# A change to a kernel

A Trainium2 kernel in raw Bass. Each change is traced through the code before it is run; then its result is given, and at the end why.

## The inputs

From the reference program:

~~~python
D_MODEL = 1024
BATCH = 1
SEQ = 512
DEPTH = 2
GROUP_WIDTH = D_MODEL // 4
N_GROUP_HEADS = 4
HEAD_DIM = GROUP_WIDTH // N_GROUP_HEADS
SC_KERNEL = 3
CF_KERNEL = 31
FFN_KERNEL = 3
MOBA_BLOCK = 256
MOBA_TOPK = 3
QUERY_BLOCK = 128
ROPE_THETA = 500000.0
ROPE_DIM = HEAD_DIM // 4
MLA_Q_RANK = 3 * GROUP_WIDTH // 2
MLA_KV_RANK = GROUP_WIDTH // 2
MLA_NOPE_DIM = HEAD_DIM
MLA_ROPE_DIM = HEAD_DIM // 2
MLA_V_DIM = HEAD_DIM
D_FF = ((8 * D_MODEL // 3 + 127) // 128) * 128
EPS = 1e-6
NEG = -1e30
SC_COLS = 3 * GROUP_WIDTH
CF_COLS = 2 * GROUP_WIDTH
MOBA_COLS = 3 * GROUP_WIDTH
MLA_COLS = MLA_Q_RANK + MLA_KV_RANK + MLA_ROPE_DIM
IN_COLS = SC_COLS + CF_COLS + MOBA_COLS + MLA_COLS
SPLITS = (SC_COLS, SC_COLS + CF_COLS, SC_COLS + CF_COLS + MOBA_COLS)
MIX_WIDTH = 4 * GROUP_WIDTH
kernel_name = "hybrid_parallel_conv_moba_mla_block"
_drawn_inputs = setup_inputs
def setup_inputs(seed: int = 0) -> dict:
    key = jax.random.key(seed)
    ks = jax.random.split(key, 20)
    f32 = jnp.float32
    def nrm(k, shape, scale):
        return jax.random.normal(k, shape, f32) * scale
    def gain(k, shape):
        return 1.0 + 0.02 * jax.random.normal(k, shape, f32)
    L = DEPTH
    return {
        "x": jax.random.normal(ks[0], (BATCH, SEQ, D_MODEL), f32),
        "norm_mix_pre": gain(ks[1], (L, D_MODEL)),
        "norm_mix_post": gain(ks[2], (L, D_MODEL)),
        "norm_ffn_pre": gain(ks[3], (L, D_MODEL)),
        "norm_ffn_post": gain(ks[4], (L, D_MODEL)),
        "w_in": nrm(ks[5], (L, D_MODEL, IN_COLS), D_MODEL ** -0.5),
        "conv_a": nrm(ks[6], (L, SC_KERNEL, GROUP_WIDTH), SC_KERNEL ** -0.5),
        "conv_b": nrm(ks[7], (L, CF_KERNEL, GROUP_WIDTH), CF_KERNEL ** -0.5),
        "conv_b_bias": nrm(ks[8], (L, GROUP_WIDTH), 0.01),
        "ln_b_gain": gain(ks[9], (L, GROUP_WIDTH)),
        "ln_b_bias": nrm(ks[10], (L, GROUP_WIDTH), 0.01),
        "mla_q_norm": gain(ks[11], (L, MLA_Q_RANK)),
        "mla_kv_norm": gain(ks[12], (L, MLA_KV_RANK)),
        "w_uq": nrm(ks[13], (L, MLA_Q_RANK, N_GROUP_HEADS * (MLA_NOPE_DIM + MLA_ROPE_DIM)), MLA_Q_RANK ** -0.5),
        "w_ukv": nrm(ks[14], (L, MLA_KV_RANK, N_GROUP_HEADS * (MLA_NOPE_DIM + MLA_V_DIM)), MLA_KV_RANK ** -0.5),
        "w_out": nrm(ks[15], (L, MIX_WIDTH, D_MODEL), MIX_WIDTH ** -0.5),
        "w_ffn_up": nrm(ks[16], (L, D_MODEL, 2 * D_FF), D_MODEL ** -0.5),
        "conv_ffn": nrm(ks[17], (L, FFN_KERNEL, 2 * D_FF), FFN_KERNEL ** -0.5),
        "w_ffn_down": nrm(ks[18], (L, D_FF, D_MODEL), D_FF ** -0.5),
    }
def setup_inputs(seed=0):
    import zlib
    import numpy as np
    out = dict(_drawn_inputs(seed))
    spreads = {}
    factors = {'norm_ffn_post': 3.274,
     'conv_b_bias': 4.33,
     'ln_b_gain': 10.462,
     'ln_b_bias': 35.045,
     'mla_q_norm': 8.0,
     'mla_kv_norm': 8.0}
    for name, (base, spread) in spreads.items():
        noise = np.random.default_rng([zlib.crc32(name.encode()), seed]).standard_normal(out[name].shape)
        drawn = base * np.exp(spread * noise) if base else spread * noise
        out[name] = __import__('jax').numpy.asarray(drawn.astype(out[name].dtype))
    for name, factor in factors.items():
        out[name] = (out[name] * factor).astype(out[name].dtype)
    return out
~~~

## The kernel

This version passes the check below. Parts that the changes do not touch are left out, as marked.

~~~python
import concourse.bass as bass
from concourse import mybir
from contextlib import ExitStack
P = 128
T = 512
TC = T // P
D = 1024
KD = D // P
HALF = D // 2
DEPTH = 2
GW = 256
HEADS = 4
DH = 64
MLA_ROPE = 32
MLA_QK = DH + MLA_ROPE
Q_RANK, KV_RANK = 384, 128
D_FF = 2816
NF = D_FF // P
EPS = 1e-6
MASKED = -1e30
MOBA_SCALE = DH ** -0.5
MLA_SCALE = MLA_QK ** -0.5
CF_TAPS, SC_TAPS, FFN_TAPS = 31, 3, 3
SC0 = 0
CF0 = 3 * GW
MB0 = CF0 + 2 * GW
ML0 = MB0 + 3 * GW
KR0 = ML0 + Q_RANK + KV_RANK
SMALL = []
# ... lines 30 to 34 left out
NSMALL = _at
VC = {n: a for n, a, _ in SMALL}
VC["conv_ffn"] = NSMALL
NVEC = NSMALL + FFN_TAPS * 2 * NF
HALFROWS = NVEC // 2
W_IN_COLS = ([CF0 + GW, CF0, CF0 + GW + P, CF0 + P]
             + [MB0, MB0 + GW, MB0 + P, MB0 + GW + P]
             + [None, None]
             + [ML0 + Q_RANK, KR0 - DH]
             + [ML0, ML0 + P, ML0 + 2 * P]
             + [SC0 + 2 * GW, SC0, SC0 + GW, SC0 + 2 * GW + P, SC0 + P, SC0 + GW + P])
U_VAL = 8
U_KR = 11
U_UKV, U_UR, U_UQ = 21, 22, 23
U_OUT = 24
U_UP = U_OUT + 2 * KD
U_DOWN = U_UP + 2 * NF
NU = U_DOWN + 2 * NF
RAW, SPLIT = 3, 4
LEAD = 3
assert NU % SPLIT == 0
G_CF, G_QK, G_V, G_CKV, G_KR, G_CQ, G_SC = 0, 4, 8, 10, 11, 12, 15
G_MK, G_MV, G_MR, G_MQ, G_PV = 21, 23, 25, 26, 28
G_UP = 36
NG = G_UP + 2 * NF
STAT, SCORE0, PT_BANKS = 4, 5, (2, 3)
RING = (0, 1, 2, 3, 5, 6)
CF_BANK = 7
LATENT_BANKS = (5, 3, 6, 7, 0, 1, 2)
PV_BANKS = (0, 1, 7)
UP_BANKS = (4, 5, 6, 7)
MIX, FFN = 0, 1
def bank_of(g):
    if g < G_MK:
        return RING[g % len(RING)]
    if g < G_PV:
        return LATENT_BANKS[g - G_MK]
    if g < G_UP:
        return PV_BANKS[(g - G_PV) % 3]
    return UP_BANKS[(g - G_UP) % 4]
def bank_user(g):
    if bank_of(g) == CF_BANK:
        return None
    return max(u for u in range(g) if bank_of(u) == bank_of(g))
def y_bank(stage, c):
    return (4 + 2 * c) % 8 if stage == MIX else 2 * c
EVENTS = ["ckv", "cq", "ln"]
SQUARES = dict(ckv=1, cq=3, ln=2)
WIDTH = dict(ckv=KV_RANK, cq=Q_RANK, ln=GW)
NEV = len(EVENTS)
NSQ = sum(SQUARES.values())
NADD = NSQ - NEV
def squares_before(ev):
    return sum(SQUARES[e] for e in EVENTS[:EVENTS.index(ev)])
def adds_before(ev):
    return sum(SQUARES[e] - 1 for e in EVENTS[:EVENTS.index(ev)])
RMS_ORDER = [("y", 0), ("y", 1), ("x", 0), ("x", 1), ("y", 2), ("y", 3), ("x", 2), ("x", 3)]
def rms_no(l, stage, what, c):
    if l < 0:
        return c
    if (l, stage) == (DEPTH - 1, FFN):
        return TC + l * 16 + 8 + c
    return TC + l * 16 + stage * 8 + RMS_ORDER.index((what, c))
CF_VECTOR = {3: 2, 4: 1, 5: 1, 6: 1, 7: 1, 8: 4, 9: 4, 10: 4, 11: 2, 12: 4, 13: 4, 14: 3}
CF_SCALAR = {3: 1, **{g: 3 for g in range(4, 14)}}
assert sum(CF_VECTOR.values()) == CF_TAPS and sum(CF_SCALAR.values()) == CF_TAPS
N_ATT = 2 * HEADS * TC
NPROB = 3
TRAIL = 3
VALUES_AFTER = (3, 5, 6)
ATT_TAIL = TRAIL + 5
def hybrid_trunk_kernel(nc, inp, rope_tables, out):
# ... lines 107 to 109 left out
    ALU = mybir.AluOpType
    ACT = mybir.ActivationFunctionType
    def fp(ap):
        return ap.bitcast(f32)
    with ExitStack() as ctx:
        def sem(name):
            return ctx.enter_context(nc.semaphore(name))
        at = [-(-nc.sbuf_base // 32) * 32]
        def place(name, shape, dt, offset=None, width=4):
            size = width
            for n in shape[1:]:
                size *= n
            if offset is None:
                offset = at[0]
                at[0] += -(-size // 32) * 32
            return nc.alloc_sbuf_tensor_at(name, shape, dt, offset=offset)
        x = place("x", [P, TC, D], f32)
        xn = place("xn", [P, KD, 2, T], f32r)
        slots_at = at[0]
        hid = place("hid", [P, NF, 2, T], f32r)
        SLOT = 2 * T * 4
        raw = place("raw", [P, RAW, 8 * P], f32)
        wsp = place("wsp", [P, SPLIT, 2, 8 * P], f32r)
        ident = place("ident", [P, P], f32)
# ... lines 134 to 160 left out
        Y_SLOT = dict(a=0, b=2, c=4, d=6)
        QM, KM, VM, VL, CQN, CKVN, PT = 8, 10, 12, 14, 16, 19, 16
        def slot(n):
            return slots_at + n * SLOT
        vm = hid[:, VM:VM + 2, :, :].rearrange("p a b t -> p (a b t)").rearrange("p (s c d) -> p s c d", s=2, c=TC)
# ... lines 166 to 170 left out
        def pt_of(h, c, s):
            tile = pt_early if c < 2 else pt_late
            return tile[:, h % 2, s, 0:c + 1, (c % 2) * P:(c % 2 + 1) * P]
        cf_u = place("cf_u", [P, 2, T + CF_TAPS - 1], f32, slot(VL))
        sc_w = place("sc_w", [P, T], f32, slot(VL) + 5120)
        rot = place("rot", [P, 2, T], f32, slot(Y_SLOT["d"]))
        shuf = place("shuf", [P, T], f32, slot(Y_SLOT["d"] + 1))
        cf_th = place("cf_th", [P, 2, T], f32, slot(Y_SLOT["c"]))
        kr = place("kr", [P, 2, T], f32r, slot(Y_SLOT["c"] + 1))
        ml_rot = place("ml_rot", [P, T], f32, slot(Y_SLOT["d"]))
        ml_shuf = place("ml_shuf", [P, T], f32, slot(Y_SLOT["d"]) + 4 * T)
        ml_rope = place("ml_rope", [P, 2, T], f32r, slot(Y_SLOT["d"] + 1))
        cf_tmp = place("cf_tmp", [P, 2, T], f32, slot(CQN + 2))
        lat = place("lat", [P, 4, T], f32, slot(20))
# ... lines 185 to 188 left out
        ps = ctx.enter_context(nc.psum_tensor("ps", [P, 8, T], f32))
# ... lines 190 to 208 left out
        group_done = sem("group_done")
# ... lines 210 to 239 left out
        vm_hi = sem("vm_hi")
        vm_ready = sem("vm_ready")
        vl_hi = sem("vl_hi")
        vl_ready = sem("vl_ready")
        lat_in = sem("lat_in")
        lat_norm = sem("lat_norm")
        lat_hi = sem("lat_hi")
        lat_ready = sem("lat_ready")
        kr_taken = sem("kr_taken")
        kr_done = sem("kr_done")
        kr_hi = sem("kr_hi")
        kr_lo = sem("kr_lo")
        kr_placed = sem("kr_placed")
        keys_moved = sem("keys_moved")
        queries_moved = sem("queries_moved")
# ... lines 255 to 273 left out
        tanh_done = sem("tanh_done")
        f_done = sem("f_done")
        f_hi = sem("f_hi")
        f_ready = sem("f_ready")
        stored = sem("stored")
        def weight_source(l, u):
            if u in (U_VAL, U_VAL + 1):
                r0 = (u - U_VAL) * 4 * P
                v = inp["w_in"][l, r0:r0 + 4 * P, MB0 + 2 * GW:MB0 + 3 * GW]
                return v.rearrange("(k p) n -> p k n", p=P), 4, 2 * P
            if u < U_UKV:
                n = P if u != U_KR else MLA_QK
                v = inp["w_in"][l, :, W_IN_COLS[u]:W_IN_COLS[u] + n]
                return v.rearrange("(k p) n -> p k n", p=P), KD, n
            if u == U_UKV:
                return inp["w_ukv"][l, :, :].rearrange("(k p) n -> p k n", p=P), 1, 2 * GW
            if u < U_OUT:
                c0, n = (GW, P) if u == U_UR else (0, GW)
                return inp["w_uq"][l, :, c0:c0 + n].rearrange("(k p) n -> p k n", p=P), 3, n
            if u < U_UP:
                k = (u - U_OUT) % KD
                return inp["w_out"][l, k * P:(k + 1) * P, :].rearrange("(k p) n -> p k n", p=P), 1, D
            if u < U_DOWN:
                j = u - U_UP
                c0 = (j % 2) * D_FF + (j // 2) * P
                return inp["w_ffn_up"][l, :, c0:c0 + P].rearrange("(k p) n -> p k n", p=P), KD, P
            k = (u - U_DOWN) % NF
            return inp["w_ffn_down"][l, k * P:(k + 1) * P, :].rearrange("(k p) n -> p k n", p=P), 1, D
        def unit_shape(u):
            if u in (U_VAL, U_VAL + 1):
                return 4, 2 * P
            if u == U_KR:
                return KD, MLA_QK
            if u == U_UKV:
                return 1, 2 * GW
            if u in (U_UR, U_UQ):
                return 3, P if u == U_UR else GW
            return (KD, P) if u < U_OUT or U_UP <= u < U_DOWN else (1, D)
        ROWS = 2 * (KD - 1) + 2 * (NF - 1)
        def released(l, u):
            if u < U_UKV:
                return group_done, l * NG + (u + 1 if u != U_VAL else u + 2)
            if u < U_OUT:
                return group_done, l * NG + (G_MR, G_MQ, G_PV)[u - U_UKV]
            if u < U_UP:
                half, k = divmod(u - U_OUT, KD)
                if k == KD - 1:
                    return y_done, l * 2 * TC + 2 * half + 2
                return row_done, l * ROWS + half * (KD - 1) + k + 1
            if u < U_DOWN:
                return group_done, l * NG + G_UP + u - U_UP + 1
            half, k = divmod(u - U_DOWN, NF)
            if k == NF - 1:
                return y_done, l * 2 * TC + TC + 2 * half + 2
            return row_done, l * ROWS + 2 * (KD - 1) + half * (NF - 1) + k + 1
        def weights(u):
            nk, n = unit_shape(u)
            return wsp[:, u % SPLIT, :, 0:nk * n].rearrange("p s (k n) -> p s k n", n=n)
        def split_hi(act, l, u):
            l, u = l + u // NU, u % NU
            if l == DEPTH:
                return
            nk, n = unit_shape(u)
            r, turn = (l * NU + u) % RAW, (l * NU + u) // RAW
            act.wait_ge(raw_in[r], 16 * (turn + 1))
            if l * NU + u >= SPLIT:
                s, count = released(*divmod(l * NU + u - SPLIT, NU))
                act.wait_ge(s, count)
            act.activation(wsp[:, u % SPLIT, 0, 0:nk * n], raw[:, r, 0:nk * n], ACT.Copy).then_inc(hi_done, 1)
        def split_lo(eng, l, u):
            l, u = l + u // NU, u % NU
            if l == DEPTH:
                return
            nk, n = unit_shape(u)
            eng.wait_ge(hi_done, l * NU + u + 1)
            eng.tensor_tensor(wsp[:, u % SPLIT, 1, 0:nk * n], raw[:, (l * NU + u) % RAW, 0:nk * n],
                              fp(wsp[:, u % SPLIT, 0, 0:nk * n]), ALU.subtract).then_inc(lo_done, 1)
        def col(l, name, c=0):
            a = VC[name] + c
            return vec_all[:, l, a:a + 1]
        def xn_at(c, q, s):
            return xn[:, 4 * q:4 * q + 4, s, c * P:(c + 1) * P]
        def xt_at(stage, c, q):
            return ps[:, y_bank(stage, c) + q, :].rearrange("p (k t) -> p k t", t=P)
        def norm_no(l, stage):
            return 2 * l + stage + 1
        block = ctx.enter_context(nc.Block())
        @block.sync
        def _(sp):
            x_v = inp["x"][0, :, :].rearrange("(c p) f -> p c f", p=P)
            def load_x(c):
                sp.dma_start(x[:, c, :], x_v[:, c, :]).then_inc(x_in[c], 16)
            def load(l, u):
                if l * NU + u >= RAW:
                    sp.wait_ge(lo_done, l * NU + u - RAW + 1)
                src, nk, n = weight_source(l, u)
                r = (l * NU + u) % RAW
                dst = raw[:, r, 0:nk * n].rearrange("p (k n) -> p k n", n=n)
                sp.dma_start(dst, src).then_inc(raw_in[r], 16)
            def load_gain(stage, i, name, l):
                sp.dma_start(gains[stage][:, i, :], inp[name][l, :].partition_broadcast(P)).then_inc(gain_in, 16)
            def place_heads(l):
                sp.wait_ge(group_done, l * NG + G_MK)
                sp.wait_ge(kr_lo, l + 1)
                for h in (1, 3):
                    sp.dma_start(fp(ml_k[h][DH:MLA_QK, :, :]), fp(kr[DH:MLA_QK, :, :])).then_inc(kr_placed, 16)
                sp.wait_ge(kn_ready, l * 2 + 2)
                for h in (1, 3):
                    sp.dma_start(fp(ml_k[h][0:DH, :, :]), fp(ml_k[h - 1][DH:P, :, :])).then_inc(keys_moved, 16)
                sp.wait_ge(qn_ready, l * 2 + 2)
                for h in (1, 3):
                    sp.dma_start(fp(ml_q[h][0:DH, :, :]), fp(ml_q[h - 1][DH:P, :, :])).then_inc(queries_moved, 16)
                sp.wait_ge(keys_moved, (l + 1) * 32)
                for h in (0, 2):
                    sp.dma_start(fp(ml_k[h][DH:MLA_QK, :, :]), fp(kr[DH:MLA_QK, :, :])).then_inc(kr_placed, 16)
                sp.wait_ge(rope_ready, l + 1)
                sp.wait_ge(queries_moved, (l + 1) * 32)
                for h in range(HEADS):
                    r0 = MLA_ROPE * h
                    sp.dma_start(fp(ml_q[h][DH:MLA_QK, :, :]), fp(ml_rope[r0:r0 + MLA_ROPE, :, :])).then_inc(rope_placed, 16)
            load_x(0)
            load_x(1)
# ... lines 396 to 402 left out
            for l in range(DEPTH):
                for u in range(NU):
# ... lines 405 to 413 left out
                    if u == U_DOWN + NF + 5:
                        sp.wait_ge(row_done, l * ROWS + 2 * (KD - 1) + NF - 1 + 2)
                        load_gain(FFN, 0, "norm_ffn_post", l)
                        if l + 1 < DEPTH:
# ... lines 418 to 424 left out
        def _(pe):
            def product(dst, a, b, start, stop):
                pe.matmul(dst, a[0], b[0], start=start, stop=False, skip_group_check=True)
                pe.matmul(dst, a[0], b[1], start=False, stop=False, skip_group_check=True)
                return pe.matmul(dst, a[1], b[0], start=False, stop=stop, skip_group_check=True)
            def pair(tile, rows_=slice(0, P)):
                return tile[rows_, 0, :], tile[rows_, 1, :]
            def weights_ready(l, u):
                pe.wait_ge(lo_done, l * NU + u + 1)
            def dense(u, bank, rhs, m=P, c0=0, cols=slice(0, T)):
                w = weights(u)
                nk = len(rhs)
                for k in range(nk):
                    last = product(ps[0:m, bank, cols], (w[:, 0, k, c0:c0 + m], w[:, 1, k, c0:c0 + m]), rhs[k],
                                   k == 0, k == nk - 1)
                return last
            x_pairs = [pair(xn[:, k]) for k in range(KD)]
            def bank_free(l, g):
                if g < G_QK:
                    s, count = (cf_tanh if g % 2 == 0 else glu_done), l * 2 + g // 2 + 1
                elif g < G_V:
                    s, count = qk_taken, l * 4 + g - G_QK + 1
                elif g < G_CKV:
                    s, count = vm_ready, l * 2 + g - G_V + 1
                elif g == G_CKV:
                    s, count = lat_in, l * 4 + 1
                elif g == G_KR:
                    s, count = kr_taken, l + 1
                elif g < G_SC:
                    s, count = lat_in, l * 4 + g - G_CQ + 2
                elif g < G_MK:
                    c, kind = divmod(g - G_SC, 3)
                    s, count = (sc_gate, sc_prod, sc_val)[kind], l * 2 + c + 1
                elif g < G_MV:
                    s, count = kn_ready, l * 2 + g - G_MK + 1
                elif g < G_MR:
                    s, count = vl_ready, l * 2 + g - G_MV + 1
                elif g == G_MR:
                    s, count = q_taken, l + 1
                elif g < G_PV:
                    s, count = qn_ready, l * 2 + g - G_MQ + 1
                elif g < G_UP:
                    s, count = pv_ready, l * 2 * HEADS + g - G_PV + 1
                else:
                    s, count = taps_done, l * 2 * NF + g - G_UP + 1
                pe.wait_ge(s, count)
            def bank_taken_over(l, g):
                user = bank_user(g)
                if user is not None:
                    bank_free(l, user)
            def transposes_x(n, stage, c):
                pe.wait_ge(xs_done, n * TC + c + 1)
                for q in range(2):
                    for i in range(4):
                        k = 4 * q + i
                        last = pe.transpose(xt_at(stage, c, q)[:, i, :], xs[:, c % 2, k * P:(k + 1) * P], ident[:, :])
                    last.then_inc(xt_done, 1)
            def first_groups(l, n, stage, u0, g0):
                for half in range(2):
                    cols = slice(half * 2 * P, (half + 1) * 2 * P)
                    pe.wait_ge(xl_done, n * 2 * TC + 4 * half + 4)
                    for j in range(4):
                        weights_ready(l, u0 + j)
                        last = dense(u0 + j, bank_of(g0 + j), [(a[:, cols], b[:, cols]) for a, b in x_pairs], cols=cols)
                        if half:
                            last.then_inc(group_done, 1)
                        elif j >= 2:
                            if n == 0:
                                pe.wait_ge(vec_set, DEPTH)
                            transposes_x(n, stage, j)
            def row_product(l, u, k, nk, stage, half):
                weights_ready(l, u)
                w = weights(u)
# ... lines 498 to 507 left out
            def stat(ev, l):
                n = SQUARES[ev]
                if n > 1:
                    pe.wait_ge(add_done, l * NADD + adds_before(ev) + n - 1)
                else:
                    pe.wait_ge(sq_done, l * NSQ + squares_before(ev) + n)
                if ev == "cq":
                    pe.wait_ge(lat_norm, l * 4 + 1)
                elif ev == "ln":
                    pe.wait_ge(cf_cent, l * 2 + 2)
                for c in range(TC):
                    last = pe.matmul(ps[:, STAT, c:c + 1], sq[:, 0, c * P:(c + 1) * P], ones[:, 0:1],
                                     start=True, stop=True)
                last.then_inc(stat_done, 1)
            def spread(ev, l):
                pe.wait_ge(rstd_done, l * NEV + EVENTS.index(ev) + 1)
                for c in range(TC):
                    last = pe.matmul(ps[:, STAT, c * P:(c + 1) * P], rstd[:, c:c + 1].to_broadcast([P, P]),
                                     ident[:, :], start=True, stop=True)
                last.then_inc(spread_done, 1)
# ... lines 528 to 533 left out
                last.then_inc(vt_done, 1)
            transposes_x(0, FFN, 0)
            transposes_x(0, FFN, 1)
            for l in range(DEPTH):
                first_groups(l, 2 * l, FFN, 0, 0)
                for g in range(4, G_MK):
                    if g >= len(RING):
                        bank_taken_over(l, g)
                    if g in (G_V, G_V + 1):
                        weights_ready(l, U_VAL + 1)
                        for h in range(2):
                            c = 2 * (g - G_V) + h
                            for k in range(KD):
                                w = weights(U_VAL + k // 4)
                                xk = [xn[:, k, s, c * P:(c + 1) * P] for s in range(2)]
                                last = product(ps[:, bank_of(g), h * GW:(h + 1) * GW], xk,
                                               (w[:, 0, k % 4, :], w[:, 1, k % 4, :]), k == 0, k == KD - 1)
                    else:
                        weights_ready(l, g)
                        last = dense(g, bank_of(g), x_pairs, m=MLA_QK if g == G_KR else P)
                    last.then_inc(group_done, 1)
                    if g == 13:
                        stat("ckv", l)
                    if g == 15:
                        spread("ckv", l)
                    if g == 17:
# ... lines 560 to 571 left out
                for i in range(2):
                    g = G_MK + i
                    bank_taken_over(l, g)
                    dense(U_UKV, bank_of(g), [pair(hid[:, CKVN])], c0=i * P).then_inc(group_done, 1)
                wkv = weights(U_UKV)
                for half in range(2):
                    g = G_MV + half
                    bank_taken_over(l, g)
                    for j in range(2):
                        c = 2 * half + j
                        last = product(ps[:, bank_of(g), j * GW:(j + 1) * GW],
                                       [hid[:, CKVN, s, c * P:(c + 1) * P] for s in range(2)],
                                       [wkv[:, s, 0, GW:2 * GW] for s in range(2)], True, True)
                    last.then_inc(group_done, 1)
                pe.wait_ge(lat_ready, l * 4 + 4)
                latents = [pair(hid[:, CQN + j]) for j in range(3)]
                weights_ready(l, U_UR)
                bank_taken_over(l, G_MR)
                dense(U_UR, bank_of(G_MR), latents).then_inc(group_done, 1)
                weights_ready(l, U_UQ)
                for i in range(2):
                    g = G_MQ + i
                    bank_taken_over(l, g)
                    dense(U_UQ, bank_of(g), latents, c0=i * P).then_inc(group_done, 1)
                    if i == 0:
                        stat("ln", l)
# ... lines 598 to 619 left out
                def transposes(t):
                    c = t % TC
                    pe.wait_ge(prob_done, l * N_ATT + t + 1)
                    if t >= 2:
                        pe.wait_ge(pt_ready, l * N_ATT + t - 1)
                    else:
                        bank_free(l, (G_MQ + 1, G_MK + 1)[t])
                    for kc in range(c + 1):
                        last = pe.transpose(ps[:, PT_BANKS[t % 2], kc * P:(kc + 1) * P],
                                            prob[:, t % NPROB, kc * P:(kc + 1) * P], ident[:, :])
                    last.then_inc(pt_done, 1)
# ... lines 631 to 699 left out
            def sums(ev, l):
                for k in range(1, SQUARES[ev]):
                    pool.wait_ge(sq_done, l * NSQ + squares_before(ev) + k + 1)
                    if k > 1:
                        pool.wait_ge(add_done, l * NADD + adds_before(ev) + k - 1)
                    pool.tensor_tensor(sq[:, 0, :], sq[:, 0, :], sq[:, 1, :], ALU.add).then_inc(add_done, 1)
            def rsqrt(ev, l):
                pool.wait_ge(var_done, l * NEV + EVENTS.index(ev) + 1)
                pool.tensor_tensor(rstd[:, :], var[:, :], power[:, :], ALU.pow).then_inc(rstd_done, 1)
            def token_rsqrt(n):
                i = n % 16
                pool.wait_ge(rms_var, n + 1)
                pool.tensor_tensor(rms_r[:, i:i + 1], rms_v[:, i:i + 1], power[:, 0:1], ALU.pow).then_inc(rms_rstd, 1)
# ... lines 713 to 749 left out
        def _(dve):
            class Steps:
                n = 0
                def mark(self, ins):
                    ins.then_inc(v_step, 1)
                    self.n += 1
                def wait(self):
                    dve.wait_ge(v_step, self.n)
            st = Steps()
            def own(s, count):
                dve.wait_ge(s, count)
            def group_ready(g, l):
                dve.wait_ge(group_done, l * NG + g + 1)
            def token_var(n):
                i = n % 16
                dve.wait_ge(ssq_done, n + 1)
                dve.tensor_scalar(rms_v[:, i:i + 1], ssq[:, i:i + 1], 1.0 / D, EPS, ALU.mult, ALU.add)\
                   .then_inc(rms_var, 1)
            def token_scale(n):
                dve.wait_ge(rms_rstd, n + 1)
                return rms_r[:, n % 16:n % 16 + 1]
            def update(l, stage, c):
                n = l * 2 * TC + stage * TC + c
                r = token_scale(rms_no(l, stage, "y", c))
                b = y_bank(stage, c)
                if n:
                    own(x_done, n)
                dve.scalar_tensor_tensor(yt[:, :, :], ps[:, b:b + 2, :], r,
                                         gains[stage][:, 0, :].rearrange("p (b f) -> p b f", f=HALF),
                                         ALU.mult, ALU.mult).then_inc(yt_done, 1)
                own(yt_done, n + 1)
                dve.tensor_tensor(x[:, c, :], x[:, c, :], yt[:, :, :].rearrange("p b f -> p (b f)"), ALU.add)\
                   .then_inc(x_done, 1)
            def normed(l, stage, c):
                n = norm_no(l, stage)
                r = token_scale(rms_no(l, stage, "x", c))
                if n * TC + c >= 2:
                    dve.wait_ge(xt_done, (n * TC + c - 2) * 2 + 2)
                dve.scalar_tensor_tensor(xs[:, c % 2, :], x[:, c, :], r, gains[stage][:, 1, :], ALU.mult, ALU.mult)\
                   .then_inc(xs_done, 1)
            def normed_lo(l, stage, c):
                n = norm_no(l, stage)
                for q in range(2):
                    dve.wait_ge(xh_done, (n * TC + c) * 2 + q + 1)
                    dve.tensor_tensor(xn_at(c, q, 1), xt_at(stage, c, q), fp(xn_at(c, q, 0)), ALU.subtract)\
                       .then_inc(xl_done, 1)
            def vectors(l):
                dve.wait_ge(vt_done, l + 1)
                st.mark(dve.tensor_copy(vec_all[:, l, :], ps[:, 5 + l, 0:NVEC]))
                st.wait()
                a = VC["conv_b"]
                dve.tensor_scalar(vec_all[:, l, a:a + 2 * CF_TAPS], ps[:, 5 + l, a:a + 2 * CF_TAPS], 0.5, None,
                                  ALU.mult).then_inc(vec_set, 1)
            def start(c):
                return rms_no(-1, FFN, "x", c)
# ... lines 805 to 822 left out
            normed_lo(-1, FFN, 3)
            def event_var(ev, l):
                dve.wait_ge(stat_done, l * NEV + EVENTS.index(ev) + 1)
                dve.tensor_scalar(var[:, :], ps[:, STAT, 0:TC], 1.0 / WIDTH[ev], EPS, ALU.mult, ALU.add)\
                   .then_inc(var_done, 1)
            def scale_ready(ev, l):
                dve.wait_ge(spread_done, l * NEV + EVENTS.index(ev) + 1)
            for l in range(DEPTH):
                own(vec_set, l + 1)
                dve.memset(cf_u[:, :, 0:CF_TAPS - 1], 0.0)
                st.mark(dve.memset(sc_u[:, 0:SC_TAPS - 1], 0.0))
                def rotate(e, shuf_, table, half, rows_, g, taken, count):
                    mask = [(j + half) % (2 * half) if j < 2 * half else j for j in range(32)]
                    src = ps[rows_, bank_of(g), :]
                    dve.tensor_tensor(e, src, table[rows_, 0, :], ALU.mult)
                    dve.stream_shuffle(shuf_, src, mask).then_inc(taken, 1)
                    own(taken, count)
                    st.mark(dve.tensor_tensor(shuf_, shuf_, table[rows_, 1, :], ALU.mult))
                    st.wait()
                    return dve.tensor_tensor(e, e, shuf_, ALU.add)
                def rot_lo(n):
                    dve.wait_ge(rot_hi, l * 5 + n + 1)
                    dst, e = hid[:, (QM, KM, QM + 1, KM + 1)[n]], rot[:, n % 2, :]
                    dve.tensor_tensor(dst[:, 1, :], e, fp(dst[:, 0, :]), ALU.subtract).then_inc(qk_ready, 1)
                def group_a_lo(c):
                    dve.wait_ge(y_hi, l * 4 + c + 1)
                    dst = hid[:, Y_SLOT["a"] + c]
                    dve.tensor_tensor(dst[:, 1, :], sc_w[:, :], fp(dst[:, 0, :]), ALU.subtract).then_inc(y_ready, 1)
                cf_j = 0
                for g in range(G_MK):
                    if g >= 1:
                        split_lo(dve, l, g + LEAD)
                    if g == G_V + 1:
                        rot_lo(3)
                    if G_V < g <= G_V + 2:
                        i = g - 1 - G_V
                        dve.wait_ge(vm_hi, l * 2 + i + 1)
                        dve.tensor_tensor(vm[:, 1, 2 * i:2 * i + 2, :],
                                          ps[:, bank_of(g - 1), :].rearrange("p (c d) -> p c d", c=2),
                                          fp(vm[:, 0, 2 * i:2 * i + 2, :]), ALU.subtract).then_inc(vm_ready, 1)
                    if g == G_KR + 2:
                        dve.wait_ge(kr_hi, l + 1)
                        dve.tensor_tensor(kr[DH:MLA_QK, 1, :], rot[DH:MLA_QK, 0, :], fp(kr[DH:MLA_QK, 0, :]),
                                          ALU.subtract).then_inc(kr_lo, 1)
                    if g in (14, 18):
                        event_var("ckv" if g == 14 else "cq", l)
                    if g == 16:
                        scale_ready("ckv", l)
                        dve.tensor_tensor(lat[:, 3, :], lat[:, 3, :], ps[:, STAT, :], ALU.mult).then_inc(lat_norm, 1)
                    if g == 18:
                        dve.wait_ge(lat_hi, l * 4 + 1)
# ... lines 874 to 974 left out
                def head_rows(h):
                    return slice(DH * (h % 2), DH * (h % 2) + DH)
# ... lines 977 to 1056 left out
                def taps(p, half):
                    j = 2 * p + half
                    cc = c_v if half else c_g
                    bank = bank_of(G_UP + j)
                    dve.wait_ge(tap_done, l * 2 * NF + j + 1)
                    st.mark(dve.scalar_tensor_tensor(cc[:, 1:T], ps[:, bank, 0:T - 1],
                                                     col(l, "conv_ffn", 2 * NF + half * NF + p), cc[:, 1:T],
                                                     ALU.mult, ALU.add))
                    st.wait()
                    dve.scalar_tensor_tensor(cc[:, 2:T], ps[:, bank, 0:T - 2], col(l, "conv_ffn", half * NF + p),
                                             cc[:, 2:T], ALU.mult, ALU.add).then_inc(taps_done, 1)
                def hidden_lo(p):
                    dve.wait_ge(f_hi, l * NF + p + 1)
                    dve.tensor_tensor(hid[:, p, 1, :], c_v[:, :], fp(hid[:, p, 0, :]), ALU.subtract)\
                       .then_inc(f_ready, 1)
# ... lines 1072 to 1124 left out
        def _(act):
# ... lines 1126 to 1129 left out
            def square_x(n, c):
                i = n % 16
                if n:
                    act.wait_ge(ssq_done, n)
                act.activation(junk[:, :], x[:, c, :], ACT.Square, accum_out=ssq[:, i:i + 1]).then_inc(ssq_done, 1)
            def square_y(l, stage, c):
                n = rms_no(l, stage, "y", c)
                i = n % 16
                b = y_bank(stage, c)
                act.wait_ge(ssq_done, n)
                act.wait_ge(y_done, l * 2 * TC + stage * TC + c + 1)
                act.activation(junk[:, :].rearrange("p (b f) -> p b f", f=HALF), ps[:, b:b + 2, :], ACT.Square,
                               accum_out=ssq[:, i:i + 1]).then_inc(ssq_done, 1)
            def square_new(l, stage, c):
                act.wait_ge(x_done, l * 2 * TC + stage * TC + c + 1)
                square_x(rms_no(l, stage, "x", c), c)
            def normed_hi(l, stage, c):
                n = norm_no(l, stage)
                for q in range(2):
                    act.wait_ge(xt_done, (n * TC + c) * 2 + q + 1)
                    act.activation(xn_at(c, q, 0), xt_at(stage, c, q), ACT.Copy).then_inc(xh_done, 1)
            def square(ev, k, src, l):
                if k == 0:
                    if l or EVENTS.index(ev):
                        act.wait_ge(stat_done, l * NEV + EVENTS.index(ev))
                elif k >= 2:
                    act.wait_ge(add_done, l * NADD + adds_before(ev) + k - 1)
                act.activation(sq[:, min(k, 1), :], src, ACT.Square).then_inc(sq_done, 1)
            def group_ready(g, l):
                act.wait_ge(group_done, l * NG + g + 1)
            for c in range(2):
                act.wait_ge(x_in[c], 16)
# ... lines 1162 to 1174 left out
            for l in range(DEPTH):
                act.wait_ge(vec_set, l + 1)
                def rot_hi_part(n):
                    act.wait_ge(rot_done, l * 5 + n + 1)
                    if n < 4:
                        dst, e = hid[:, (QM, KM, QM + 1, KM + 1)[n]], rot[:, n % 2, :]
                    else:
                        dst, e = ml_rope, ml_rot[:, :]
                    act.activation(dst[:, 0, :], e, ACT.Copy).then_inc(rot_hi, 1)
                def group_a_hi(c):
                    act.wait_ge(sc_val, l * 2 + c + 1)
                    act.activation(hid[:, Y_SLOT["a"] + c, 0, :], sc_w[:, :], ACT.Copy).then_inc(y_hi, 1)
                def latent(j, g):
                    group_ready(g, l)
                    act.activation(lat[:, j, :], ps[:, bank_of(g), :], ACT.Copy).then_inc(lat_in, 1)
                cf_j = 0
                for g in range(G_MK):
# ... lines 1192 to 1196 left out
                        act.activation(rot[:, c, :], ps[:, bank_of(g), :], ACT.Tanh, scale=0.5).then_inc(cf_tanh, 1)
                    if G_QK < g <= G_V:
                        rot_hi_part(g - 1 - G_QK)
                    if G_V < g <= G_V + 2:
                        i = g - 1 - G_V
                        group_ready(g - 1, l)
                        act.activation(vm[:, 0, 2 * i:2 * i + 2, :],
                                       ps[:, bank_of(g - 1), :].rearrange("p (c d) -> p c d", c=2),
                                       ACT.Copy).then_inc(vm_hi, 1)
                    for _ in range(CF_SCALAR.get(g, 0)):
                        j, cf_j = cf_j, cf_j + 1
                        if j == 0:
                            act.wait_ge(glu_done, l * 2 + 2)
                            act.activation(cf_out[:, 1, :], cf_u[:, 1, 0:T], ACT.Identity, scale=col(l, "conv_b", 1),
                                           bias=col(l, "conv_b_bias", 1)).then_inc(cf_prod, 1)
# ... lines 1212 to 1216 left out
                    if g == G_KR + 1:
                        act.wait_ge(kr_done, l + 1)
                        act.activation(kr[DH:MLA_QK, 0, :], rot[DH:MLA_QK, 0, :], ACT.Copy).then_inc(kr_hi, 1)
                    if g == 11:
                        latent(3, G_CKV)
# ... lines 1222 to 1241 left out
                    if g >= G_SC and (g - G_SC) % 3 == 0:
# ... lines 1243 to 1245 left out
                        group_ready(g, l)
                        act.activation(sc_w[:, :], ps[:, bank_of(g), :], ACT.Copy).then_inc(sc_gate, 1)
                    if g == 20:
                        for c in range(2):
# ... lines 1250 to 1252 left out
                for i in range(2):
                    group_ready(G_MK + i, l)
                    act.activation(ml_k[2 * i][:, 0, :], ps[:, bank_of(G_MK + i), :], ACT.Copy).then_inc(kn_hi, 1)
                act.wait_ge(y_ready, l * 4 + 2)
                for half in range(2):
# ... lines 1258 to 1327 left out
                def first_tap(p, half):
                    j = 2 * p + half
                    group_ready(G_UP + j, l)
                    if p:
                        act.wait_ge(f_ready if half else f_done, l * NF + p)
                    act.activation((c_v if half else c_g)[:, :], ps[:, bank_of(G_UP + j), :], ACT.Copy,
                                   scale=col(l, "conv_ffn", 4 * NF + half * NF + p)).then_inc(tap_done, 1)
                def hidden_hi(p):
                    act.wait_ge(f_done, l * NF + p + 1)
                    act.activation(hid[:, p, 0, :], c_v[:, :], ACT.Copy).then_inc(f_hi, 1)
# ... lines 1338 to 1372 left out
_WEIGHTS = ["x", "w_in", "w_uq", "w_ukv", "w_out", "w_ffn_up", "w_ffn_down",
            "norm_mix_pre", "norm_mix_post", "norm_ffn_pre", "norm_ffn_post"]
ROPE_THETA = 500000.0
def rope_table(dim, first, period, np):
    half = dim // 2
    inv = (1.0 / (np.float32(ROPE_THETA) ** (np.arange(0, dim, 2, dtype=np.float32) / np.float32(dim))))
    ang = np.arange(T, dtype=np.float32)[:, None] * inv.astype(np.float32)[None, :]
    table = np.zeros((2, P, T), np.float32)
    table[0] = 1.0
    for p0 in range(first, P, period):
        for j in range(dim):
            table[0, p0 + j] = np.cos(ang[:, j % half])
            table[1, p0 + j] = np.sin(ang[:, j % half]) * np.float32(-1.0 if j < half else 1.0)
    return table
def kernel(**inputs):
# ... lines 1388 to 1392 left out
    def dram(name, a):
        arrays[name] = a
        return nc.dram_tensor(name, a.shape, mybir.dt.from_np(a.dtype), kind="ExternalInput").ap()
    heads = {"w_uq": np.asarray(inputs["w_uq"]).reshape(DEPTH, Q_RANK, HEADS, MLA_QK),
             "w_ukv": np.asarray(inputs["w_ukv"]).reshape(DEPTH, KV_RANK, HEADS, 2 * DH)}
    by_part = {name: np.concatenate([w[..., 0:DH].reshape(DEPTH, w.shape[1], -1),
                                     w[..., DH:].reshape(DEPTH, w.shape[1], -1)], axis=2)
               for name, w in heads.items()}
    inp = {name: dram(f"in_{name}", np.ascontiguousarray(by_part.get(name, inputs[name]))) for name in _WEIGHTS}
    inp["vectors"] = dram("in_vectors", np.concatenate(
        [np.asarray(inputs[name]).reshape(DEPTH, -1, P) for name in [n for n, _, _ in SMALL] + ["conv_ffn"]], axis=1))
    tables = [dram("rope_moba", rope_table(DH // 4, 0, DH, np)),
              dram("rope_mla", rope_table(MLA_ROPE, 0, MLA_ROPE, np))]
    out = nc.dram_tensor("out_x", (1, T, D), mybir.dt.float32, kind="ExternalOutput").ap()
    hybrid_trunk_kernel(nc, inp, tables, out)
    r = run_bass_kernel_spmd(nc, [arrays], core_ids=[0])
    return r.results[0]["out_x"]
~~~

## The check

Each version is built for the chip and then run in the instruction-level simulator with its race detector on. The run must end, and the outputs must be finite and agree with the reference within bounds. A version can fail by a data race, a semaphore race, a deadlock, NaN or inf, wrong values, a read of memory that it has not written, or a refusal by the build. The simulator fills memory that was never written with NaN and refuses most reads of bytes that still belong to an earlier tile.

## Change 1, to the kernel above

~~~diff
--- before.py
+++ after.py
@@ -39,12 +39,13 @@
 HALFROWS = NVEC // 2
 W_IN_COLS = ([CF0 + GW, CF0, CF0 + GW + P, CF0 + P]
              + [MB0, MB0 + GW, MB0 + P, MB0 + GW + P]
-             + [None, None]
-             + [ML0 + Q_RANK, KR0 - DH]
+             + [None, None, None]
+             + [ML0 + Q_RANK]
              + [ML0, ML0 + P, ML0 + 2 * P]
              + [SC0 + 2 * GW, SC0, SC0 + GW, SC0 + 2 * GW + P, SC0 + P, SC0 + GW + P])
-U_VAL = 8
-U_KR = 11
+U_VAL, VAL_K = 8, (3, 3, 2)
+U_CKV = U_VAL + len(VAL_K)
+VKR = GW + MLA_ROPE
 U_UKV, U_UR, U_UQ = 21, 22, 23
 U_OUT = 24
 U_UP = U_OUT + 2 * KD
@@ -60,11 +61,15 @@
 STAT, SCORE0, PT_BANKS = 4, 5, (2, 3)
 RING = (0, 1, 2, 3, 5, 6)
 CF_BANK = 7
+VAL_BANKS = (2, STAT, 3, 5)
+CKV_BANK = 6
 LATENT_BANKS = (5, 3, 6, 7, 0, 1, 2)
 PV_BANKS = (0, 1, 7)
 UP_BANKS = (4, 5, 6, 7)
 MIX, FFN = 0, 1
 def bank_of(g):
+    if g in (G_CKV, G_KR):
+        return CKV_BANK if g == G_CKV else STAT
     if g < G_MK:
         return RING[g % len(RING)]
     if g < G_PV:
@@ -72,10 +77,12 @@
     if g < G_UP:
         return PV_BANKS[(g - G_PV) % 3]
     return UP_BANKS[(g - G_UP) % 4]
-def bank_user(g):
-    if bank_of(g) == CF_BANK:
+def banks_of(g):
+    return VAL_BANKS[2 * (g - G_V):2 * (g - G_V) + 2] if g in (G_V, G_V + 1) else (bank_of(g),)
+def bank_user(g, bank):
+    if bank == CF_BANK:
         return None
-    return max(u for u in range(g) if bank_of(u) == bank_of(g))
+    return max((u for u in range(g) if bank in banks_of(u)), default=None)
 def y_bank(stage, c):
     return (4 + 2 * c) % 8 if stage == MIX else 2 * c
 EVENTS = ["ckv", "cq", "ln"]
@@ -175,6 +182,7 @@
         sc_w = place("sc_w", [P, T], f32, slot(VL) + 5120)
         rot = place("rot", [P, 2, T], f32, slot(Y_SLOT["d"]))
         shuf = place("shuf", [P, T], f32, slot(Y_SLOT["d"] + 1))
+        kr_tok = place("kr_tok", [P, TC, MLA_QK], f32, slot(Y_SLOT["c"]))
         cf_th = place("cf_th", [P, 2, T], f32, slot(Y_SLOT["c"]))
         kr = place("kr", [P, 2, T], f32r, slot(Y_SLOT["c"] + 1))
         ml_rot = place("ml_rot", [P, T], f32, slot(Y_SLOT["d"]))
@@ -245,6 +253,7 @@
         lat_norm = sem("lat_norm")
         lat_hi = sem("lat_hi")
         lat_ready = sem("lat_ready")
+        kr_copied = sem("kr_copied")
         kr_taken = sem("kr_taken")
         kr_done = sem("kr_done")
         kr_hi = sem("kr_hi")
@@ -277,14 +286,13 @@
         f_ready = sem("f_ready")
         stored = sem("stored")
         def weight_source(l, u):
-            if u in (U_VAL, U_VAL + 1):
-                r0 = (u - U_VAL) * 4 * P
-                v = inp["w_in"][l, r0:r0 + 4 * P, MB0 + 2 * GW:MB0 + 3 * GW]
-                return v.rearrange("(k p) n -> p k n", p=P), 4, 2 * P
+            if U_VAL <= u < U_CKV:
+                k0, nk = sum(VAL_K[:u - U_VAL]), VAL_K[u - U_VAL]
+                v = inp["w_vkr"][l, k0 * P:(k0 + nk) * P, :]
+                return v.rearrange("(k p) n -> p k n", p=P), nk, VKR
             if u < U_UKV:
-                n = P if u != U_KR else MLA_QK
-                v = inp["w_in"][l, :, W_IN_COLS[u]:W_IN_COLS[u] + n]
-                return v.rearrange("(k p) n -> p k n", p=P), KD, n
+                v = inp["w_in"][l, :, W_IN_COLS[u]:W_IN_COLS[u] + P]
+                return v.rearrange("(k p) n -> p k n", p=P), KD, P
             if u == U_UKV:
                 return inp["w_ukv"][l, :, :].rearrange("(k p) n -> p k n", p=P), 1, 2 * GW
             if u < U_OUT:
@@ -300,10 +308,8 @@
             k = (u - U_DOWN) % NF
             return inp["w_ffn_down"][l, k * P:(k + 1) * P, :].rearrange("(k p) n -> p k n", p=P), 1, D
         def unit_shape(u):
-            if u in (U_VAL, U_VAL + 1):
-                return 4, 2 * P
-            if u == U_KR:
-                return KD, MLA_QK
+            if U_VAL <= u < U_CKV:
+                return VAL_K[u - U_VAL], VKR
             if u == U_UKV:
                 return 1, 2 * GW
             if u in (U_UR, U_UQ):
@@ -312,7 +318,7 @@
         ROWS = 2 * (KD - 1) + 2 * (NF - 1)
         def released(l, u):
             if u < U_UKV:
-                return group_done, l * NG + (u + 1 if u != U_VAL else u + 2)
+                return group_done, l * NG + (G_CKV if U_VAL <= u < U_CKV else G_CKV + 1 if u == U_CKV else u + 1)
             if u < U_OUT:
                 return group_done, l * NG + (G_MR, G_MQ, G_PV)[u - U_UKV]
             if u < U_UP:
@@ -355,6 +361,9 @@
             return xn[:, 4 * q:4 * q + 4, s, c * P:(c + 1) * P]
         def xt_at(stage, c, q):
             return ps[:, y_bank(stage, c) + q, :].rearrange("p (k t) -> p k t", t=P)
+        def val_at(i, c0, c1):
+            b0, b1 = VAL_BANKS[2 * i:2 * i + 2]
+            return ps[:, b0:b1 + 1:b1 - b0, c0:c1]
         def norm_no(l, stage):
             return 2 * l + stage + 1
         block = ctx.enter_context(nc.Block())
@@ -468,8 +477,8 @@
                 else:
                     s, count = taps_done, l * 2 * NF + g - G_UP + 1
                 pe.wait_ge(s, count)
-            def bank_taken_over(l, g):
-                user = bank_user(g)
+            def bank_taken_over(l, g, bank=None):
+                user = bank_user(g, bank_of(g) if bank is None else bank)
                 if user is not None:
                     bank_free(l, user)
             def transposes_x(n, stage, c):
@@ -537,20 +546,26 @@
             for l in range(DEPTH):
                 first_groups(l, 2 * l, FFN, 0, 0)
                 for g in range(4, G_MK):
-                    if g >= len(RING):
+                    if g in (G_V, G_V + 1):
+                        for c, bank in zip((2 * (g - G_V), 2 * (g - G_V) + 1), banks_of(g)):
+                            bank_taken_over(l, g, bank)
+                            for k in range(KD):
+                                if k % 3 == 0:
+                                    weights_ready(l, U_VAL + k // 3)
+                                w = weights(U_VAL + k // 3)
+                                xk = [xn[:, k, s, c * P:(c + 1) * P] for s in range(2)]
+                                last = product(ps[:, bank, 0:VKR], xk,
+                                               (w[:, 0, k % 3, :], w[:, 1, k % 3, :]), k == 0, k == KD - 1)
+                    elif g == G_KR:
                         bank_taken_over(l, g)
-                    if g in (G_V, G_V + 1):
-                        weights_ready(l, U_VAL + 1)
-                        for h in range(2):
-                            c = 2 * (g - G_V) + h
-                            for k in range(KD):
-                                w = weights(U_VAL + k // 4)
-                                xk = [xn[:, k, s, c * P:(c + 1) * P] for s in range(2)]
-                                last = product(ps[:, bank_of(g), h * GW:(h + 1) * GW], xk,
-                                               (w[:, 0, k % 4, :], w[:, 1, k % 4, :]), k == 0, k == KD - 1)
+                        pe.wait_ge(kr_copied, l * 2 + 2)
+                        for c in range(TC):
+                            last = pe.transpose(ps[0:MLA_QK, bank_of(g), c * P:(c + 1) * P], kr_tok[:, c, :], ident[:, :])
                     else:
-                        weights_ready(l, g)
-                        last = dense(g, bank_of(g), x_pairs, m=MLA_QK if g == G_KR else P)
+                        bank_taken_over(l, g)
+                        u = U_CKV if g == G_CKV else g
+                        weights_ready(l, u)
+                        last = dense(u, bank_of(g), x_pairs)
                     last.then_inc(group_done, 1)
                     if g == 13:
                         stat("ckv", l)
@@ -857,8 +872,7 @@
                     if G_V < g <= G_V + 2:
                         i = g - 1 - G_V
                         dve.wait_ge(vm_hi, l * 2 + i + 1)
-                        dve.tensor_tensor(vm[:, 1, 2 * i:2 * i + 2, :],
-                                          ps[:, bank_of(g - 1), :].rearrange("p (c d) -> p c d", c=2),
+                        dve.tensor_tensor(vm[:, 1, 2 * i:2 * i + 2, :], val_at(i, 0, GW),
                                           fp(vm[:, 0, 2 * i:2 * i + 2, :]), ALU.subtract).then_inc(vm_ready, 1)
                     if g == G_KR + 2:
                         dve.wait_ge(kr_hi, l + 1)
@@ -1200,9 +1214,9 @@
                     if G_V < g <= G_V + 2:
                         i = g - 1 - G_V
                         group_ready(g - 1, l)
-                        act.activation(vm[:, 0, 2 * i:2 * i + 2, :],
-                                       ps[:, bank_of(g - 1), :].rearrange("p (c d) -> p c d", c=2),
-                                       ACT.Copy).then_inc(vm_hi, 1)
+                        act.activation(vm[:, 0, 2 * i:2 * i + 2, :], val_at(i, 0, GW), ACT.Copy).then_inc(vm_hi, 1)
+                        act.activation(kr_tok[:, 2 * i:2 * i + 2, :], val_at(i, VKR - MLA_QK, VKR), ACT.Copy)\
+                           .then_inc(kr_copied, 1)
                     for _ in range(CF_SCALAR.get(g, 0)):
                         j, cf_j = cf_j, cf_j + 1
                         if j == 0:
@@ -1399,6 +1413,9 @@
                                      w[..., DH:].reshape(DEPTH, w.shape[1], -1)], axis=2)
                for name, w in heads.items()}
     inp = {name: dram(f"in_{name}", np.ascontiguousarray(by_part.get(name, inputs[name]))) for name in _WEIGHTS}
+    w_in = np.asarray(inputs["w_in"])
+    inp["w_vkr"] = dram("in_w_vkr", np.concatenate([w_in[:, :, MB0 + 2 * GW:MB0 + 3 * GW],
+                                                    w_in[:, :, KR0:KR0 + MLA_ROPE]], axis=2))
     inp["vectors"] = dram("in_vectors", np.concatenate(
         [np.asarray(inputs[name]).reshape(DEPTH, -1, P) for name in [n for n, _, _ in SMALL] + ["conv_ffn"]], axis=1))
     tables = [dram("rope_moba", rope_table(DH // 4, 0, DH, np)),
~~~

### Trace

1. The hunks, in order.
- Constants: W_IN_COLS gets three None entries. VAL_K = (3, 3, 2), so value units are 8, 9, 10. U_CKV = 11 and VKR = 288.
- Banks: VAL_BANKS (2, 4, 3, 5), CKV_BANK 6. G_KR goes to STAT (bank 4). `banks_of` is new and `bank_user` is rewritten.
- New tile `kr_tok` [P, 4, 96] at slot 4; new semaphore `kr_copied`.
- `weight_source`, `unit_shape`, `released` follow the new units. `val_at` is a two-bank view.
- PE: value groups run per bank, G_KR becomes four transposes, and the others go through U_CKV or g.
- DVE: the vm low part reads `val_at`.
- ACT: vm high part, then a second copy into `kr_tok`.
- Host: array `w_vkr`.

2. Weight units. For k = 0, 3, 7, `k // 3` gives 0, 1, 2 and `k % 3` gives 0, 0, 1, matching (3, 3, 2). The largest unit has 3*288 = 864 columns against 1024. Row starts are 0, 384, 768 with 384, 384, 256 rows, 1024 in all. W_IN_COLS index 11 is ML0 + Q_RANK, and index 12 is still ML0. Shapes agree.

3. Weight slot release. Units 8 to 10 are released at group_done 10, when groups 8 and 9 have finished. Unit 11 is released at 11, when group 10, its only reader, is done. Unit 12 keeps 13. No slot is overwritten early.

4. Does the three-unit value block deadlock? Group 9 needs lo_done 11, which is unit 10, split at g = 7 with LEAD = 3. Unit 12 reuses unit 8's slot and waits for group 9. Group 9 waits for banks 3 and 5, whose users are group 3 (`glu_done` 2) and group 4 (`qk_taken` 1). Neither count needs a value copy, and the threshold of 10 equals the old one for unit 8. For G_KR, `kr_copied` 2 comes from ACT at g = 10, whose unit-13 split needs of PE only group_done 10. No cycle appears in the printed lines.

5. Bank handover. Group 8 takes bank 2 (user 2, `cf_tanh` 2) and bank 4 (user None). The last printed contents of bank 4 are the FFN-side x transposes of c = 2 (banks 4, 5). `first_groups` waits for all xl_done before its second half, so they have been read. Group 10 takes bank 6, user 5, `qk_taken` 2. Group 12 takes bank 0 (user 6), 14 takes 2 (user 8), 15 takes 3 and 16 takes 5 (user 9), 17 takes 6 (user 10, `lat_in` 1). The second ACT read of banks 2 to 5 is covered for PE because PE waited for `kr_copied` 2 at g = 11.

6. The view. `2:5:2` gives banks 2 and 4, `3:6:2` gives 3 and 5, and the inner range is 256 columns. That matches vm's [P, 2, 256]. The token copy takes columns 192 to 288, so rope columns 256 to 287 become rows 64 to 95 after the transpose, which is the DH:MLA_QK range that `kr` uses. Each output is [96, 128] from [128, 96], and four of them fill 512 columns of bank 4. All bytes of `kr_tok` are written by ACT before `kr_copied` reaches 2.

7. `kr_tok` lies in slot 4, 1536 bytes, beside `cf_th`. The preceding hidden values there were read by PE before group 8 of the next layer, which ACT waits for through `group_ready(8, l)`. Later ACT work waits for groups past G_KR, such as the cq latents. The exact `cf_th` write is left out.

8. STAT is now read by the rope rotation of `kr` and then written by `stat("ckv", l)` after g = 13. PE waits only on `sq_done` there. ACT waits for `kr_done` at g = 12; a square issued after that point carries the order to PE, while one issued at g = 11 would not. The square's place is among lines 1222 to 1241, left out, so this stays undecided.

9. ACT's new instruction and its neighbours. ACT issues:
`act.activation(vm[:, 0, ...], val_at(i, 0, GW), ACT.Copy).then_inc(vm_hi, 1)`
and directly after it
`act.activation(kr_tok[...], val_at(i, VKR - MLA_QK, VKR), ACT.Copy)` with `.then_inc(kr_copied, 1)`.
DVE issues `dve.wait_ge(vm_hi, l * 2 + i + 1)` and then a `tensor_tensor` reading `val_at(i, 0, GW)`. Is the DVE read ordered against the second ACT read?

10. For l = 0, i = 0: vm_hi becomes 1 when the first ACT copy completes. DVE may then read banks 2 and 4 on all partitions. ACT at the same moment starts reading columns 192 to 287 of banks 2 and 4 on all partitions. DVE never waits for `kr_copied`; its only printed waiter is PE at g = 11. ACT does not wait for `vm_ready` between the two copies. DVE's preceding `split_lo(dve, l, 12)` waits for a high split that cannot follow this second copy, since vm_hi itself is earlier than it. For i = 1 the same happens on banks 3 and 5, and again in layer 1.

11. Are two reads a fault? The Trainium skill's PSUM page says two different engines on one bank and 32-partition quadrant at once raise PSUM_COLLISION, explicitly including a ScalarE read with a VectorE read, at the same or disjoint columns, and the readers mostly get wrong data. The printed parts of the old code hand a bank from ACT to DVE only after ACT's last read: vm_hi, xh_done, tap_done. The second copy behind vm_hi breaks that hand-over, and the check counts a PSUM bank conflict among data races.

12. Weighing. Units, releases, views and the transpose geometry hold. Two bank matters remain: the undecided STAT reuse, and the ACT/DVE overlap on banks 2, 4 and then 3, 5, which follows from printed lines because both become ready at the same vm_hi increment. The overlap comes first in time, at group 8 of layer 0. The forecast is a PSUM bank conflict between ACT's `kr_tok` copy and DVE's vm subtraction.

Verdict before the run: it fails with a data race (chance of passing: 22 in 100).

### Result

The version failed with a data race.

~~~text
PsumBankConflict: PSUM bank conflict (core 0): DVE READ(ps) and the earlier Activation READ(ps) both use PSUM bank 2, partitions 0-31, and nothing orders them: the earlier instruction is Activation instruction #51 and engine DVE is only synchronized with Activation instructions through #50.
Prior Instruction I-10255 : ACT Activation out=[dt.float32@kr_tok_84_set:[[384, 128], [1, 192]]] in=[dt.float32@ps_set+1216:[[4096, 128], [1024, 2], [1, 96]], 0, 1, 0] func=ActivationFunctionType.Copy  update:S[kr_copied]++1
Current Instruction I-7949 : DVE TensorTensor wait:S[vm_hi]>=1 out=[dt.float32r@hid_51_set+13312:[[22528, 128], [1, 512]]] in=[dt.float32@ps_set+1024:[[4096, 128], [1024, 2], [1, 256]], dt.float32@hid_51_set+12288:[[22528, 128], [1, 512]]] op=AluOpType.subtract  update:S[vm_ready]++1
~~~

## Trying a fix

Steps 9 to 11 found this: DVE's vm subtraction waits for `vm_hi` 1, Activation #50, while the `kr_tok` copy is #51, still reading PSUM bank 2. The last reader must carry `vm_hi`, so the copies swap. Step 8's bank 4 hand-over likewise lacks `kr_taken`; `stat("ckv", l)` gets that wait.

~~~diff
--- before.py
+++ after.py
@@ -569,4 +569,5 @@
                     last.then_inc(group_done, 1)
                     if g == 13:
+                        bank_free(l, G_KR)
                         stat("ckv", l)
                     if g == 15:
@@ -1215,7 +1216,7 @@
                         i = g - 1 - G_V
                         group_ready(g - 1, l)
-                        act.activation(vm[:, 0, 2 * i:2 * i + 2, :], val_at(i, 0, GW), ACT.Copy).then_inc(vm_hi, 1)
                         act.activation(kr_tok[:, 2 * i:2 * i + 2, :], val_at(i, VKR - MLA_QK, VKR), ACT.Copy)\
                            .then_inc(kr_copied, 1)
+                        act.activation(vm[:, 0, 2 * i:2 * i + 2, :], val_at(i, 0, GW), ACT.Copy).then_inc(vm_hi, 1)
                     for _ in range(CF_SCALAR.get(g, 0)):
                         j, cf_j = cf_j, cf_j + 1
~~~

The increment of `vm_hi` now follows both ACT reads, so DVE is ordered after them, and `vm_ready` passes that order to PE. The wait for `kr_taken` comes after group 13 is issued; DVE must finish the `kr` rotation before its g = 13 wait for `kr_hi`, and that rotation needs no statistic, so no cycle is seen. The remaining risk is an overlap of `kr_tok` with `cf_th` in left-out lines. A pass is likely. Chance of passing: 85 in 100.

The patched version passed the check.

The run confirms the order with both hunks in, not on a chip. The swap cures the reported fault; DVE's `vm` subtraction now starts after both copies. The second hunk was not tested alone: "Step 8's bank 4 hand-over likewise lacks `kr_taken`" rests on the left-out place of the square, so that wait may be order already present. If it adds order, `stat("ckv", l)` starts only after the rotation's reads of bank 4, since `rotate` increments its `taken` semaphore on the shuffle; the rest of the rotation may still overlap it.

## Why change 1 failed

The message and the Trainium skill's PSUM page give the rule: two engines on one bank and quadrant need an order, reads included. Before the change ACT read each value bank once, and `vm_hi` rode on that read. A chip could raise the collision error and return wrong data wherever the two reads overlap in time. On hardware the swap rests on ScalarE's queue being strict FIFO, as the page says.

The trace in hindsight. The forecast was right, by the real cause; steps 9 to 11 decided it.

False: step 7, "beside `cf_th`": both tiles are placed at `slot(Y_SLOT["c"])`, so 1536 bytes per partition overlap. Step 12, "both become ready at the same vm_hi increment": of the two, DVE alone waits for it; ACT's second copy is simply next in its queue.

Step 10's dismissal of `split_lo(dve, l, 12)` rested on ACT's left-out split; the message bears it out with "through #50". The reason it gives, "since vm_hi itself is earlier than it", does not follow: that `vm_hi` precedes the second copy says nothing of where ACT issues the split. Step 8's STAT doubt rested on left-out lines. The first run stopped before it, and the patched version waits for `kr_taken` there, so whether the wait was needed stays unsettled.

To carry over. When a second PSUM read is added on an engine behind an existing one, check that another engine using the same bank and quadrant is ordered after the last of the reads, even when both sides only read. The semaphore it waits for can ride on that last read, or it can wait for a further one that does.
